# A change to a kernel

A Trainium2 kernel in raw Bass. Each change is traced through the code before it is run; then its result is given, and at the end why.

## The inputs

From the reference program:

~~~python
D_MODEL = 1024
BATCH = 1
SEQ = 256
DEPTH = 1
SSD_INNER = 2 * D_MODEL
SSD_HEAD_DIM = 64
SSD_HEADS = SSD_INNER // SSD_HEAD_DIM
SSD_GROUPS = 8
SSD_HEADS_PER_GROUP = SSD_HEADS // SSD_GROUPS
SSD_STATE = 128
SSD_CONV = 4
SSD_CHUNK = 128
SSD_CONV_DIM = SSD_INNER + 2 * SSD_GROUPS * SSD_STATE
SC_WIDTH = D_MODEL
SC_KERNEL = 3
N_EXPERTS = 64
TOP_K = 8
N_EXPERT_GROUPS = 8
TOPK_EXPERT_GROUPS = 4
D_EXPERT = 256
ROUTED_SCALE = 2.5
MOE_BLOCK = 128
LN_EPS = 1e-5
RMS_EPS = 1e-5
ALPHA = (2.0 * DEPTH) ** 0.25
BETA = (8.0 * DEPTH) ** -0.25
_IN_SIZES = (SSD_INNER, SSD_CONV_DIM, SSD_HEADS, SC_WIDTH, SC_WIDTH, SC_WIDTH, D_MODEL, D_MODEL)
IN_COLS = int(sum(_IN_SIZES))
IN_SPLITS = [int(v) for v in np.cumsum(_IN_SIZES)[:-1]]
DEPTH_2 = 2
HEAD_DIM = 64
FOX_HEADS = 8
FOX_WIDTH = FOX_HEADS * HEAD_DIM
POOL_GROUPS = 4
POOL_WINDOWS = (2, 4, 8, 16)
POOL_WIDTH = D_MODEL - FOX_WIDTH
POOL_GROUP_DIM = POOL_WIDTH // POOL_GROUPS
Q_BLOCK = 128
DECAY_LORA = 64
def setup_inputs(seed=0):
    out = dict(first_inputs(seed))
    for name, value in second_inputs(seed + 1).items():
        if name != "x":
            out[name + "_2"] = value
    return out
def setup_inputs(seed=0):
    import zlib
    import numpy as np
    out = dict(_drawn_inputs(seed))
    spreads = {}
    factors = {'ssd_conv_b': 8.0,
     'ssd_D': 7.569,
     'ssd_norm_w': 2.861,
     'hy_q_gain_2': 4.024,
     'hy_k_gain_2': 4.089,
     'rw_k_k_2': 6.462,
     'rw_ln_b_2': 6.932}
    for name, (base, spread) in spreads.items():
        noise = np.random.default_rng([zlib.crc32(name.encode()), seed]).standard_normal(out[name].shape)
        drawn = base * np.exp(spread * noise) if base else spread * noise
        out[name] = __import__('jax').numpy.asarray(drawn.astype(out[name].dtype))
    for name, factor in factors.items():
        out[name] = (out[name] * factor).astype(out[name].dtype)
    return out
~~~

## The kernel

This version passes the check below. Parts that the changes do not touch are left out, as marked.

~~~python
from contextlib import ExitStack
import concourse.bass as bass
from concourse import mybir
F32 = mybir.dt.float32
F32R = mybir.dt.float32r
ALU = mybir.AluOpType
ACT = mybir.ActivationFunctionType
AX_X = mybir.AxisListType.X
P = 128
T = 256
NT = T // P
D = 1024
KC = D // P
INNER = 2 * D
HEADS = 32
GROUPS = 8
HPG = HEADS // GROUPS
HD = 64
STATE = 128
XBC = INNER + 2 * GROUPS * STATE
EXPERTS = 64
# ... lines 22 to 29 left out
CH = 64
# ... lines 31 to 35 left out
SLOTS = 6
TW = 2048
BANKS = 8
R_BUFS = (3, 14)
TILE_STAGES = [("ada1", 12), ("z", 8), ("xbc", 16), ("sc", 12), ("gates", 8), ("ssd_out", 8), ("sc_out", 4),
# ... lines 41 to 59 left out
def gate_up_tile(e, half):
    return (3 * e - 1 if e else 0) + half
def down_tile(e, last=False):
    return 3 * e + (2 if last else 4)
TILES = starts(TILE_STAGES)
UNITS = starts(UNIT_STAGES)
# ... lines 66 to 72 stand in the diff
CONST = starts(CONST_COLS)
N_CONST = CONST["end"]
SSDP = starts([("dt_w", KC * HEADS), ("conv_w", 32 * 4), ("conv_b", 32), ("sc_w", KC * 3), ("norm_w", 16)])
ROWS1 = starts([("dt_bias", HEADS), ("A_log", HEADS), ("D", HEADS), ("router_bias", EXPERTS)])
P2 = starts([("mix_norm", 2 * KC), ("ffn_norm", 2 * KC), ("pool_scale", 4), ("mu", 6 * KC)])
ROWS2 = starts([("f_bias", FOX_H), ("q_gain", HD), ("k_gain", HD)])
def build(nc, a, out, dbg=None):
    with ExitStack() as ctx:
        ring_at = (nc.sbuf_base + 31) // 32 * 32
        ring = ctx.enter_context(nc.sbuf_tensor("ring", [P, SLOTS, TW], F32))
        ring_lo = nc.alloc_sbuf_tensor_at("ring_lo", [P, SLOTS, TW], F32R, offset=ring_at)
# ... lines 84 to 87 left out
        cst = ctx.enter_context(nc.sbuf_tensor("cst", [P, N_CONST], F32))
        small = ctx.enter_context(nc.sbuf_tensor("small", [P, 520], F32))
        twin_at = (nc.sbuf_base + 31) // 32 * 32
        twin = ctx.enter_context(nc.sbuf_tensor("twin", [P, TW], F32))
# ... lines 92 to 95 left out
        ps = ctx.enter_context(nc.psum_tensor("ps", [P, BANKS, 512], F32))
        sems = {}
        def sem(name):
            if name not in sems:
                sems[name] = ctx.enter_context(nc.semaphore(name))
            return sems[name]
        def buf(i, n=1):
            return arena[:, i * TW:(i + n) * TW]
        def rbuf(i, n=1):
            return arena_r[:, (i - R_BUFS[0]) * TW:(i - R_BUFS[0] + n) * TW]
        def tok(ap):
            return ap.rearrange("p (t n) -> p t n", t=NT)
        def feat(ap):
            return ap.rearrange("p (c t) -> p c t", t=T)
        def const(name, n=P):
            return cst[:, CONST[name]:CONST[name] + n]
        def heads(ap, w=HD):
            return ap.rearrange("p (h d) -> p h d", d=w)
        def spread(ap, n):
            return ap.unsqueeze(2).to_broadcast([ap.shape[0], ap.shape[1], n])
        def rows(ap, n):
            return ap.unsqueeze(1).to_broadcast([ap.shape[0], n, ap.shape[1]])
        small_at = starts([("c", 8), ("st", 24), ("mv", 4), ("ms", 2), ("sq", 32), ("rs", 32), ("dt", 64), ("dA", 64),
                           ("dec", 64), ("G", 2 * (EXPERTS + 1)), ("p2", 84), ("one", 1)])
        def sml(name, n, off=0):
            at = small_at[name] + off
            return small[:, at:at + n]
        gates = sml("G", 2 * (EXPERTS + 1))
        ident, le, gt, ones = const("ident"), const("le"), const("gt"), const("ones")
        def bank(stage, i):
            return (UNITS[stage] + i) % BANKS
        def use(stage, i):
            return (UNITS[stage] + i) // BANKS
        def pb(stage, i):
            return ps[:, bank(stage, i), :]
        def claim(pe, stage, i):
            if use(stage, i):
                pe.wait_ge(sem(f"ps_read{bank(stage, i)}"), use(stage, i))
        def filled(mm, stage, i):
            mm.then_inc(sem(f"ps_full{bank(stage, i)}"), 1)
        def full(eng, stage, i):
            eng.wait_ge(sem(f"ps_full{bank(stage, i)}"), use(stage, i) + 1)
        def was_read(eng, stage, i):
            eng.wait_ge(sem(f"ps_read{bank(stage, i)}"), use(stage, i) + 1)
        def all_read(eng, stage, n):
            for i in range(max(0, n - BANKS), n):
                was_read(eng, stage, i)
        def units_in_bank(n, b):
            return (n - b + BANKS - 1) // BANKS
        def slot(stage, i):
            return (TILES[stage] + i) % SLOTS
        def loaded(pe, stage, i, rounds=0):
            pe.wait_ge(sem(f"w_loaded{slot(stage, i)}"), ((TILES[stage] + i) // SLOTS + 1 + rounds) * 16)
        def used(mm, stage, i):
            mm.then_inc(sem(f"w_used{slot(stage, i)}"), 1)
        def splits(stage, i, rounds=0):
            s, n = slot(stage, i), i // SLOTS + 1
            for name, width in TILE_STAGES:
                if name == stage:
                    break
                if name in SPLIT:
                    n += sum((TILES[name] + m) % SLOTS == s for m in range(width))
            return n + rounds
        class Steps:
            def __init__(self, eng, order):
                self.eng, self.order, self.counts = eng, order, {}
            def __call__(self, ins, name=None):
                name = name or self.order
                self.counts[name] = self.counts.get(name, 0) + 1
                ins.then_inc(sem(name), 1)
                self.eng.wait_ge(sem(name), self.counts[name])
            def read(self, ins, stage, i):
                ins.then_inc(sem(f"ps_read{bank(stage, i)}"), 1)
                self.eng.wait_ge(sem(f"ps_read{bank(stage, i)}"), use(stage, i) + 1)
        for s in range(SLOTS):
            sem(f"w_loaded{s}")
            sem(f"w_used{s}")
            sem(f"w_hi{s}")
            sem(f"w_split{s}")
        block = ctx.enter_context(nc.Block())
        x = tok(buf(2))
        h_tok = tok(buf(3))
        hT = feat(buf(4))
        mod_shift, mod_scale = buf(0)[:, 0:D], buf(0)[:, D:2 * D]
        mod_gate = buf(1)[:, 0:D]
# ... lines 181 to 184 left out
        scv = feat(buf(11))
# ... lines 186 to 190 left out
        xs_tok = buf(3, 2).rearrange("p (t n) -> p t n", t=NT)
        y_q = buf(3, 2).rearrange("p (q n) -> p q n", n=HPG * HD)
        b_tok = buf(0)[:, 0:D].rearrange("p (g n) -> p g n", n=STATE)
        yT = feat(buf(9, 2))
# ... lines 195 to 198 left out
        ssd_e = b14[:, 0:1024].rearrange("p (s n) -> p s n", s=2)
        ssd_xdt = b14[:, 1024:1536].rearrange("p (s n) -> p s n", s=2)
# ... lines 201 to 207 stand in the diff
        hid = buf(5)[:, 0:512].rearrange("p (t n) -> p t n", t=NT)
# ... lines 209 to 214 stand in the diff
        def hi_of(stage, i):
            return w_hi[slot(stage, i)] if stage in EXPERTS_OF else high3[(TILES[stage] + i) % 3]
# ... lines 217 to 260 left out
        def sp_param(name, n):
            return ssdp[:, SSDP[name]:SSDP[name] + n]
        def row1(name, n):
            return rows1[:, ROWS1[name]:ROWS1[name] + n]
        @block.sync
        def _(sp):
            for s in range(SLOTS):
                sp.dma_start(ring[:, s, :], a["weights"][s]).then_inc(sem(f"w_loaded{s}"), 16)
            with sp.Fori(1, N_TILES // SLOTS) as r:
                for s in range(SLOTS):
                    sp.wait_ge(sem(f"w_used{s}"), r)
                    sp.dma_start(ring[:, s, :], a["weights"][r * SLOTS + s]).then_inc(sem(f"w_loaded{s}"), 16)
            for n in range(N_TILES // SLOTS * SLOTS, N_TILES):
                sp.wait_ge(sem(f"w_used{n % SLOTS}"), n // SLOTS)
                sp.dma_start(ring[:, n % SLOTS, :], a["weights"][n]).then_inc(sem(f"w_loaded{n % SLOTS}"), 16)
# ... lines 276 to 284 left out
        def _(pool):
            def row(dst, src):
                return pool.dma_start(dst, src.to_broadcast([P, src.shape[1]]))
# ... lines 288 to 303 stand in the diff
            pool.wait_ge(sem("dA_ready"), 1)
            pool.wait_ge(sem("rows1_in"), 16)
            was_read(pool, "dec", 0)
            def x_dt(q):
# ... lines 308 to 313 left out
                if t == 0:
                    if q >= 2:
                        full(pool, "ssd", 4 * (q - 2) + 3)
                    pool_step(pool.tensor_tensor(heads(ssd_xd[:, q % 2, :]), heads(ssd_xdt[:, q % 2, :]),
                                                 row_heads(sml("dec", HEADS), HD, g), ALU.mult), "ssd_xd")
            x_dt(0)
            for q in range(16):
# ... lines 321 to 333 stand in the diff
            pool.dma_start(sml("p2", 84), a["p2_params"]).then_inc(sem("p2_in"), 16)
            pool.dma_start(b15[:, 0:64], a["f_w"]).then_inc(sem("f_w_in"), 16)
# ... lines 336 to 339 left out
            pool.dma_start(buf(0, 2)[:, 0:KC * 288], a["lora1"]).then_inc(sem("lora1_in"), 16)
# ... lines 341 to 359 left out
        def _(pe):
            late = []
            def carry(mm):
                if late:
                    mm.then_inc(sem(late.pop(0)), 1)
                return mm
            def used_late(stage, i):
                late.append(f"w_used{slot(stage, i)}")
            def split(stage, i, rounds=0):
                pe.wait_ge(sem(f"w_split{slot(stage, i)}"), splits(stage, i, rounds))
            def three(dst, lhs, stage, tile, cols, start, stop):
                hi, lo = lhs
                w, rest = hi_of(stage, tile)[:, cols], ring_lo[:, slot(stage, tile), cols]
                head = pe.matmul(dst, hi, w, start=start, stop=False, skip_group_check=True)
                pe.matmul(dst, hi, rest, start=False, stop=False, skip_group_check=True)
                return head, pe.matmul(dst, lo, w, start=False, stop=stop, skip_group_check=True)
            def product_tok(stage, lhs, unit, tile, ready=None):
                for t in range(NT):
                    claim(pe, stage, unit + t)
                for half in range(2):
# ... lines 380 to 382 left out
                    for t in range(NT):
                        for k in range(4 * half, 4 * half + 4):
                            head, mm = three(pb(stage, unit + t), [part[:, k, tokens(t)] for part in lhs], stage,
                                             tile + half, slice((k % 4) * 512, (k % 4 + 1) * 512),
                                             k == 0, k == KC - 1)
                            if k == 4 * half and t == 0:
                                carry(head)
                        if half:
                            filled(mm, stage, unit + t)
# ... lines 392 to 423 stand in the diff
                for n, (lhs, rhs) in enumerate(pairs):
                    mm = pe.matmul(dst, lhs, rhs, start=(n == 0), stop=(n == len(pairs) - 1))
                    if n == 0 and len(pairs) > 1:
                        carry(mm)
                filled(mm, stage, unit)
            def turn(stage, unit, blocks):
# ... lines 430 to 440 left out
            def experts(stage):
                before, count = EXPERTS_BEFORE[stage], EXPERTS_OF[stage]
                def gate_up(e, j, rounds, t, warm):
                    if warm:
                        pe.wait_ge(sem(f"hid{t}"), before + e)
                    for k in range(KC):
# ... lines 447 to 449 left out
                        head, mm = three(ps[:, 4 + t, :], (hT_hi[:, k, tokens(t)], hT_lo[:, k, tokens(t)]),
# ... lines 451 to 467 left out
                def down(e, tile, rounds, t, first, last):
# ... lines 469 to 471 left out
                    for f in range(2):
                        for half in range(2):
                            fs = slice(f * P, (f + 1) * P)
                            head, mm = three(ps[:, 2 * t + half, :], (hidT_hi[:, t, fs], hidT_lo[:, t, fs]), stage, tile,
# ... lines 476 to 482 left out
                def step(e, j, rounds=0, first=False, second=False):
                    warm = not first or before > 0
                    gate_up(e, j, rounds, 0, warm)
                    if not first:
                        turn_hidden(e - 1, 1, warm)
                        down(e - 1, down_tile(j - 1), rounds, 0, second, False)
                    gate_up(e, j, rounds, 1, warm)
                    turn_hidden(e, 0, warm)
                    if not first:
                        down(e - 1, down_tile(j - 1), rounds, 1, second, False)
# ... lines 493 to 505 left out
            def modulation(stage):
                for u in range(6):
                    claim(pe, stage, u)
                    for k in range(KC):
                        if k % 4 == 0:
                            loaded(pe, stage, 2 * u + k // 4)
                        mm = pe.matmul(pb(stage, u), c_cols[:, k, :],
                                       ring[:, slot(stage, 2 * u + k // 4), (k % 4) * 512:(k % 4 + 1) * 512],
                                       start=(k == 0), stop=(k == KC - 1))
                        if k == 0:
                            carry(mm)
                        if k == 3:
                            used(mm, stage, 2 * u)
                    filled(mm, stage, u)
                    used_late(stage, 2 * u + 1)
            pe.wait_ge(sem("c_cols"), 1)
            modulation("ada1")
            pe.wait_ge(sem("const_in"), 16)
            pe.wait_ge(sem("h1_ready"), 1)
            turn_all("h1T", h_tok, KC)
            all_read(pe, "h1T", 4)
            for u in range(4):
                product_tok("z", (hT_hi, h1_lo), 2 * u, 2 * u)
            pe.wait_ge(sem("ssdp_in"), 16)
            for t in range(NT):
                small_product("dt", t, pb("dt", t)[:, 0:HEADS],
# ... lines 532 to 542 stand in the diff
            for i in range(2):
                turn("BT", i, [bF[:, 4 * i + c, 0:P] for c in range(4)])
            pe.wait_ge(sem("dA_ready"), 1)
# ... lines 546 to 558 left out
            for q in range(16):
# ... lines 560 to 569 left out
                if t == 0:
# ... lines 571 to 574 left out
                    small_product("ssd", 4 * q + 3, pb("ssd", 4 * q + 3)[:, 0:256], [(b_tok[:, g, :], ssd_xd[:, q % 2, :])])
                else:
                    was_read(pe, "ssd", 4 * g + 3)
# ... lines 578 to 595 stand in the diff
            modulation("ada2")
            pe.wait_ge(sem("h2_ready"), 1)
            turn_all("h2T", h_tok, KC)
            all_read(pe, "h2T", 4)
# ... lines 600 to 669 left out
            for n, stage in enumerate(("rw_r", "rw_k", "rw_v")):
                for u in range(2):
                    product_tok(stage, (variant_hi[n % 2], variant_lo[n % 2]), 2 * u, 2 * u,
                                ready=lambda half: pe.wait_ge(sem("variant_lo"), 2 * n + half + 1))
# ... lines 674 to 716 left out
            def inverses(batches):
                def unit(n, k):
# ... lines 719 to 780 left out
            for c in range(4):
                t, lo = c // 2, CH * (c % 2)
                rs, tk = slice(lo, lo + CH), slice(c * CH, (c + 1) * CH)
# ... lines 784 to 794 left out
                for b in range(2):
                    claim(pe, "seq", u + b)
                    first = True
                    for p in range(4 * b, 4 * b + 4):
                        if c:
                            pe.matmul(pb("seq", u + b)[rs, (p % 4) * P:(p % 4 + 1) * P], art[:, p, 1, tk],
                                      state[:, p, :], start=first, stop=False, skip_group_check=True)
                            first = False
                    for h in range(8 * b, 8 * b + 8):
# ... lines 804 to 806 left out
                        first = False
# ... lines 808 to 824 left out
            for u in range(2):
                product_tok("rw_o", (hT_hi, hT_lo), 2 * u, 2 * u)
            pe.wait_ge(sem("f1_ready"), 1)
            turn_all("f1T", h_tok, KC)
            all_read(pe, "f1T", 4)
# ... lines 830 to 835 stand in the diff
            def copy_units(stage, n, dst, func=ACT.Copy):
                for i in range(n):
                    full(act, stage, i)
                    step.read(fn(dst(i), pb(stage, i), func), stage, i)
            def scaled_feat(stage, dst, gain):
                for i in range(4):
                    full(act, stage, i)
                    for c in range(2):
# ... lines 844 to 853 stand in the diff
                for i in ((0, 1, 2) if u < 0 else (2 * u + 3, 2 * u + 4)):
                    if i < n:
                        round_tile(stage, i)
            def round_tiles(stage, *tiles):
                for i in tiles:
                    round_tile(stage, i)
            def hT_parts(stage, gain=None):
                for i in range(4):
                    full(act, stage, i)
                    if gain is None:
                        fn(rbuf(4)[:, i * 512:(i + 1) * 512], pb(stage, i), ACT.Copy).then_inc(sem("hT_hi"), 1)
                    else:
                        for c in range(2):
                            fn(hT_hi[:, 2 * i + c, :], pb(stage, i)[:, c * T:(c + 1) * T], ACT.Copy,
                               scale=gain[:, 2 * i + c:2 * i + c + 1]).then_inc(sem("hT_hi"), 1)
# ... lines 869 to 872 left out
            def experts(stage):
                before, count = EXPERTS_BEFORE[stage], EXPERTS_OF[stage]
# ... lines 875 to 877 left out
                def hidden(e, t, warm=True):
# ... lines 879 to 881 left out
                    fn(hidT_hi[:, t, :], ps[:, 6 + t, 0:T], ACT.Copy).then_inc(sem(f"hidT_hi{t}"), 1)
# ... lines 883 to 911 left out
                while rounded[0] <= min(tile + 3, TILES["ssd_out"] - TILES["z"] - 1):
# ... lines 913 to 926 left out
                round_until(projection_tile("xbc", j))
# ... lines 928 to 931 left out
                round_until(projection_tile("sc", 3 * j))
# ... lines 933 to 937 left out
                round_until(projection_tile("gates", j))
                full(act, "gates", j)
                step.read(fn((ga, gb)[j // 8][:, j % 8, :], pb("gates", j)[:, 0:T], ACT.Sigmoid), "gates", j)
            act.wait_ge(sem("const_in"), 16)
# ... lines 942 to 947 left out
            def decay_operand(q):
                t, g = q // GROUPS, q % GROUPS
                for h in range(HPG):
                    step(fn(ssd_v[:, q % 2, h, :], gt, ACT.Copy, scale=sml("dA", 1, t * HEADS + g * HPG + h)), "ssd_v")
            decay_operand(0)
# ... lines 953 to 958 stand in the diff
                        step.read(fn(ssd_state[:, q - 1, :], pb("ssd", 4 * q - 1)[:, 0:256], ACT.Copy), "ssd", 4 * q - 1)
                full(act, "ssd", 4 * q + 1)
                step.read(fn(ssd_e[:, q % 2, :], pb("ssd", 4 * q + 1), ACT.Exp), "ssd", 4 * q + 1)
                if q >= 1:
                    act.wait_ge(sem("ssd_y"), q)
                    step(fn(square_out, y_q[:, q - 1, :], ACT.Square, accum_out=sml("sq", 1, q - 1)))
            act.wait_ge(sem("ssd_y"), 16)
            step(fn(square_out, y_q[:, 15, :], ACT.Square, accum_out=sml("sq", 1, 15)), "ssd_squares")
            root(16)
# ... lines 968 to 981 stand in the diff
            hT_parts("h2T")
            for t in range(NT):
# ... lines 984 to 990 left out
            round_tile("hy_in", 2)
# ... lines 992 to 996 left out
            for i in range(10):
                if i == 4:
                    round_tile("hy_in", 7)
                    root(32)
                    round_tile("hy_in", 8)
                elif i % 2 == 0 and i:
                    round_ahead("hy_in", i // 2, 10)
                if i == 8:
                    act.wait_ge(sem(f"w_used{slot('hy_in', 7)}"), (TILES["hy_in"] + 7) // SLOTS + 1)
                    round_tile("hy_out", 0)
                    act.wait_ge(sem(f"w_used{slot('hy_in', 8)}"), (TILES["hy_in"] + 8) // SLOTS + 1)
                    round_tile("hy_out", 1)
# ... lines 1009 to 1033 left out
            round_tiles("hy_out", 2, 3)
            round_tiles("ffn0", 0, 1)
# ... lines 1036 to 1039 left out
            round_tile("rw_r", 2)
            scaled_feat("r0T", hT, p2("mix_norm", 8, 8))
            def round_variant(n):
                for half in range(2):
                    act.wait_ge(sem("variant"), 2 * n + half + 1)
                    at = slice(half * D, (half + 1) * D)
                    fn(rbuf(11 + n % 2)[:, at], buf(6 + n % 2)[:, at], ACT.Copy).then_inc(sem("variant_hi"), 1)
# ... lines 1047 to 1114 left out
            round_tile("rw_o", 0)
# ... lines 1116 to 1118 left out
            round_tiles("rw_o", 1, 2)
            round_ahead("rw_o", 0, 4)
            round_tiles("ffn1", 0, 1)
# ... lines 1122 to 1125 left out
        def _(dve):
            step = Steps(dve, "dve_order")
            ts, tt, stt = dve.tensor_scalar, dve.tensor_tensor, dve.scalar_tensor_tensor
            M, A, S = ALU.mult, ALU.add, ALU.subtract
# ... lines 1130 to 1134 left out
            def sums_done(stage, t):
                dve.wait_ge(sem(f"down_done{t}"), EXPERTS_BEFORE[stage] + EXPERTS_OF[stage])
# ... lines 1137 to 1148 left out
            def rms_norm(dst, src, name, tiles=range(NT)):
                moments(src, tiles)
                step(tt(sml("ms", 2), mv[:, :, 0], mv[:, :, 0], M))
                step(tt(sml("ms", 2), sml("ms", 2), mv[:, :, 1], A))
                step(ts(sml("sq", 2), sml("ms", 2), RMS_EPS_2, None, A), "root_asked")
# ... lines 1154 to 1165 stand in the diff
                tt(ring_lo[:, s, :], ring[:, s, :], hi_of(stage, i).bitcast(F32), S).then_inc(sem(f"w_split{s}"), 1)
            def rest_ahead(stage, u, n):
                for i in ((0, 1, 2) if u < 0 else (2 * u + 3, 2 * u + 4)):
                    if i < n:
                        rest_of_tile(stage, i)
            def rest_of_tiles(stage, *tiles):
                for i in tiles:
                    rest_of_tile(stage, i)
            hT_hi_seen = [0]
            def hT_parts(stage, gain=None, lo=13):
                for i in range(4):
                    chunks = 1 if gain is None else 2
                    hT_hi_seen[0] += chunks
                    dve.wait_ge(sem("hT_hi"), hT_hi_seen[0])
                    for c in range(chunks):
# ... lines 1181 to 1183 left out
                        else:
                            j = 2 * i + c
                            ins = stt(out=hT_lo[:, j, :], in0=pb(stage, i)[:, c * T:(c + 1) * T],
# ... lines 1187 to 1197 left out
            def experts(stage):
                before, count = EXPERTS_BEFORE[stage], EXPERTS_OF[stage]
# ... lines 1200 to 1207 left out
                def hidden(e, t):
                    dve.wait_ge(sem(f"hidT_hi{t}"), before + e + 1)
                    tt(hidT_lo[:, t, :], ps[:, 6 + t, 0:T], hidT_hi[:, t, :].bitcast(F32), S).then_inc(sem(f"hidT{t}"), 1)
# ... lines 1211 to 1230 left out
                hidden(count - 1, 1)
            step(dve.memset(sml("one", 1), 1.0))
            dve.wait_ge(sem("c_silu"), 1)
            step(dve.tensor_copy(c_cols, spread(sml("sq", 8), P)), "c_cols")
# ... lines 1235 to 1243 stand in the diff
            rest_of_tiles("z", 1, 2)
            for u in range(3):
                rest_ahead("z", u, 8)
# ... lines 1247 to 1283 left out
            for q in range(16):
                t, g = q // GROUPS, q % GROUPS
                hs, cols = slice(g * HPG, (g + 1) * HPG), slice(g * 256, (g + 1) * 256)
                full(dve, "ssd", 4 * q)
                step.read(tt(cb_masked[:, q % 2, :], pb("ssd", 4 * q)[:, 0:P], le, M), "ssd", 4 * q)
# ... lines 1289 to 1296 stand in the diff
                    step.read(tt(heads(carried), heads(pb("ssd", 4 * q + 3)[:, 0:256]), spread(dec2[:, 1, hs], HD), M),
                              "ssd", 4 * q + 3)
                    step(tt(carried, rest, carried, A))
                    rest = carried
                full(dve, "ssd", 4 * q + 2)
                step.read(tt(y_q[:, q, :], pb("ssd", 4 * q + 2)[:, 0:256], rest, A), "ssd", 4 * q + 2)
                step(tt(y_q[:, q, :], y_q[:, q, :], zs[:, t, cols], M), "ssd_y")
# ... lines 1304 to 1313 stand in the diff
            def rest_of_merged(j):
                dve.wait_ge(sem("hi_w_o"), j + 1)
                step(tt(hT_lo[:, j, :], ga[:, j, :], hT_hi[:, j, :].bitcast(F32), S), "lo_w_o")
            for j in range(8):
                full(dve, "sc_out", j)
                step.read(tt(gb[:, j, :], pb("sc_out", j)[:, 0:T], gb[:, j, :], M), "sc_out", j)
# ... lines 1320 to 1329 stand in the diff
                step.read(tt(b14[:, 0:512], pb("w_o", i), mod_gate[:, cols], M), "w_o", i)
                step(stt(out=x[:, t, cols], in0=x[:, t, cols], scalar=ALPHA, in1=b14[:, 0:512], op0=M, op1=A))
            layer_norm(x, x)
            dve.wait_ge(sem("ln1_in"), 16)
            step(tt(x, x, rows(buf(6)[:, 0:D], NT), M))
# ... lines 1335 to 1343 stand in the diff
            best = rt[:, 128:256].rearrange("p (q k) -> p q k", k=8)
            gs = rt[:, 256:272].rearrange("p (t g) -> p t g", t=NT)
            above, equal = rt[:, 272:336], rt[:, 336:400]
            rank, masked = rt[:, 400:408], rt[:, 408:536].rearrange("p (t e) -> p t e", t=NT)
            top, rest = rt[:, 536:544], rt[:, 544:608]
# ... lines 1349 to 1389 left out
            rest_of_tile("hy_in", 2)
# ... lines 1391 to 1411 left out
            rest_of_tile("hy_in", 7)
# ... lines 1413 to 1417 left out
            rest_of_tiles("hy_in", 8, 9)
            rest_of_tiles("hy_out", 0, 1)
# ... lines 1420 to 1441 left out
            rest_of_tiles("hy_out", 2, 3)
            rest_of_tiles("ffn0", 0, 1)
# ... lines 1444 to 1460 left out
            rest_of_tile("rw_r", 2)
# ... lines 1462 to 1465 left out
            for n, m in enumerate((0, 2, 3, 1, 4, 5)):
# ... lines 1467 to 1471 left out
                for half in range(2 if n < 3 else 0):
                    dve.wait_ge(sem("variant_hi"), 2 * n + half + 1)
# ... lines 1474 to 1521 left out
            for first in range(0, 16, WIDE):
# ... lines 1523 to 1538 left out
                for lv in range(6):
                    for n in batches:
                        z, u = n % WIDE, inv_unit(n, 6 + 2 * lv if lv < 5 else 15)
                        full(dve, "inv", u)
                        if lv < 4:
                            ins = dve.tensor_copy(inv_nT(z, lv + 1), two_heads(pb("inv", u)[:, 0:256]))
# ... lines 1545 to 1547 left out
            rest_of_tile("rw_o", 0)
# ... lines 1549 to 1603 left out
            rest_of_tiles("rw_o", 1, 2)
            rest_ahead("rw_o", 0, 4)
            rest_of_tiles("ffn1", 0, 1)
# ... lines 1607 to 1670 left out
    tok_tiles(v["w_o"][0])
# ... lines 1672 to 1692 left out
    def cols(m):
        m = np.atleast_2d(m)
        return m.reshape(m.shape[0], -1, P).transpose(2, 0, 1).reshape(P, -1)
# ... lines 1696 to 1732 left out
~~~

## The check

Each version is built for the chip and then run in the instruction-level simulator with its race detector on. The run must end, and the outputs must be finite and agree with the reference within bounds. A version can fail by a data race, a semaphore race, a deadlock, NaN or inf, wrong values, a read of memory that it has not written, or a refusal by the build. The simulator fills memory that was never written with NaN and refuses most reads of bytes that still belong to an earlier tile.

## Change 1, to the kernel above

~~~diff
--- before.py
+++ after.py
@@ -66,7 +66,7 @@
 N_TILES = TILES["end"]
 EXPERTS_BEFORE = {"moe": 0, "ffn0": EXPERTS + 1, "ffn1": EXPERTS + 1 + D_FF // F_E}
 EXPERTS_OF = {"moe": EXPERTS + 1, "ffn0": D_FF // F_E, "ffn1": D_FF // F_E}
-SPLIT = ("z", "xbc", "sc", "gates", "w_o", "moe", "hy_in", "hy_out", "ffn0", "rw_r", "rw_k", "rw_v", "rw_o", "ffn1")
+SPLIT = ("z", "xbc", "sc", "gates", "ssd_out", "sc_out", "w_o", "moe", "hy_in", "hy_out", "ffn0", "rw_r", "rw_k", "rw_v", "rw_o", "ffn1")
 NEXT = {"moe": "hy_in", "ffn0": "rw_r"}
 CONST_COLS = [("ident", P), ("le", P), ("gt", P), ("ones", P), ("neg", P), ("low", P), ("rw", 2 * P),
               ("two", P), ("ind", 2), ("before", 64)]
@@ -201,7 +201,7 @@
         ssd_xd = b14[:, 1536:2048].rearrange("p (s n) -> p s n", s=2)
         cb_masked = b15[:, 1128:1384].rearrange("p (s n) -> p s n", s=2)
         y_part = b15[:, 1384:1896].rearrange("p (s n) -> p s n", s=2)
-        carried = twin[:, 0:256]
+        carried = buf(0)[:, D + 256:D + 512]
         square_out = buf(0)[:, D:D + 256]
         rt_scores = b14[:, 0:128].rearrange("p (t e) -> p t e", t=NT)
         rt = b14[:, 128:2048]
@@ -209,6 +209,8 @@
         sg = buf(5)[:, 512:1024].rearrange("p (t n) -> p t n", t=NT)
         hidT_hi, hidT_lo = (rbuf(5)[:, o:o + 512].rearrange("p (t n) -> p t n", t=NT) for o in (1024, 1536))
         hT_hi, hT_lo = feat(rbuf(4)), feat(rbuf(13))
+        y_hi, y_lo = feat(rbuf(9, 2)), feat(rbuf(5, 2))
+        scv_hi, scv_lo = feat(rbuf(3)), feat(rbuf(11))
         h1_lo = feat(rbuf(3))
         w_hi = [rbuf(i) for i in (9, 10, 11, 12, 7, 8)]
         high3 = [high[:, 0, :], high[:, 1, :], twin_r[:, :]]
@@ -288,16 +290,17 @@
             pool.dma_start(sml("c", 8), a["c"]).then_inc(sem("c_in"), 16)
             pool_step = Steps(pool, "pool_order")
             pool.dma_start(x, a["x"][0].rearrange("(t p) n -> p t n", p=P)).then_inc(sem("x_in"), 16)
-            pool.dma_start(cst[:], a["consts"]).then_inc(sem("const_in"), 16)
             row(buf(5, 2)[:, 0:3 * D], a["b_ada"][:, 0:3 * D]).then_inc(sem("b_ada1_in"), 16)
             pool.dma_start(ssdp, a["ssd_params"]).then_inc(sem("ssdp_in"), 16)
             pool.dma_start(b15[:, 616:1128], a["router_w"]).then_inc(sem("router_in"), 16)
             row(rows1, a["rows1"]).then_inc(sem("rows1_in"), 16)
-            for i in range(TILES["xbc"] - TILES["z"], TILES["ssd_out"] - TILES["z"]):
-                pool.wait_ge(sem(f"w_hi{slot('z', i)}"), splits("z", i))
-                s = slot("z", i)
-                pool.tensor_tensor(ring_lo[:, s, :], ring[:, s, :], hi_of("z", i).bitcast(F32),
-                                   ALU.subtract).then_inc(sem(f"w_split{s}"), 1)
+            def rest_of_tiles(stage, n, first=0):
+                for i in range(first, n):
+                    s = slot(stage, i)
+                    pool.wait_ge(sem(f"w_hi{s}"), splits(stage, i))
+                    pool.tensor_tensor(ring_lo[:, s, :], ring[:, s, :], hi_of(stage, i).bitcast(F32),
+                                       ALU.subtract).then_inc(sem(f"w_split{s}"), 1)
+            rest_of_tiles("z", TILES["ssd_out"] - TILES["z"], TILES["xbc"] - TILES["z"])
             def row_heads(name, width, g):
                 return spread(name[:, g * HPG:(g + 1) * HPG], width)
             all_read(pool, "xsT", 8)
@@ -321,13 +324,20 @@
                 t, g = q // GROUPS, q % GROUPS
                 if q < 15:
                     x_dt(q + 1)
+                if t == 0:
+                    continue
                 if q >= 2:
                     pool.wait_ge(sem("ssd_y"), q - 1)
                 pool_step(pool.tensor_tensor(heads(y_part[:, q % 2, :]), heads(xs_tok[:, t, g * 256:(g + 1) * 256]),
                                              row_heads(row1("D", HEADS), HD, g), ALU.mult), "ssd_skip")
+            rest_of_tiles("ssd_out", 3)
             pool.wait_ge(sem("ssd_y"), 16)
             row(buf(7, 2)[:, 0:3 * D], a["b_ada"][:, 3 * D:6 * D]).then_inc(sem("b_ada2_in"), 16)
+            rest_of_tiles("ssd_out", TILES["sc_out"] - TILES["ssd_out"], 3)
+            rest_of_tiles("sc_out", TILES["w_o"] - TILES["sc_out"])
+            all_read(pool, "ssd_out", 8)
             row(buf(6), a["ln1"]).then_inc(sem("ln1_in"), 16)
+            rest_of_tiles("w_o", 4)
             pool.wait_ge(sem("x1_ready"), 1)
             row(buf(6), a["ln2"]).then_inc(sem("ln2_in"), 16)
             pool.wait_ge(sem("x2_ready"), 1)
@@ -392,32 +402,23 @@
                     if not half:
                         used(mm, stage, tile)
                 used_late(stage, tile + 1)
-            def product_feat(stage, rhs, unit, tile):
-                loaded(pe, stage, tile)
-                for c in range(2):
-                    claim(pe, stage, unit + c)
-                    for k in range(KC):
-                        mm = pe.matmul(pb(stage, unit + c)[:, 0:T],
-                                       ring[:, slot(stage, tile), k * 256 + c * P:k * 256 + (c + 1) * P], rhs(k),
-                                       start=(k == 0), stop=(k == KC - 1))
-                        if k == 0:
-                            carry(mm)
-                    filled(mm, stage, unit + c)
-                used_late(stage, tile)
-            def split_feat(stage, unit, tile):
+            def feat_sum(stage, unit, tile, parts, cols):
+                claim(pe, stage, unit)
+                dst = pb(stage, unit)[:, 0:T]
+                hi, lo = parts
+                count = hi.shape[1]
+                for k in range(count):
+                    w, rest = hi_of(stage, tile)[:, cols(k)], ring_lo[:, slot(stage, tile), cols(k)]
+                    head = pe.matmul(dst, w, hi[:, k, :], start=(k == 0), stop=False)
+                    pe.matmul(dst, w, lo[:, k, :], start=False, stop=False)
+                    mm = pe.matmul(dst, rest, hi[:, k, :], start=False, stop=(k == count - 1))
+                    if k == 0:
+                        carry(head)
+                filled(mm, stage, unit)
+            def product_feat(stage, parts, unit, tile):
                 split(stage, tile)
                 for c in range(2):
-                    claim(pe, stage, unit + c)
-                    dst = pb(stage, unit + c)[:, 0:T]
-                    for k in range(KC):
-                        cols = slice(k * 256 + c * P, k * 256 + (c + 1) * P)
-                        w, rest = hi_of(stage, tile)[:, cols], ring_lo[:, slot(stage, tile), cols]
-                        head = pe.matmul(dst, w, hT_hi[:, k, :], start=(k == 0), stop=False)
-                        pe.matmul(dst, w, h1_lo[:, k, :], start=False, stop=False)
-                        mm = pe.matmul(dst, rest, hT_hi[:, k, :], start=False, stop=(k == KC - 1))
-                        if k == 0:
-                            carry(head)
-                    filled(mm, stage, unit + c)
+                    feat_sum(stage, unit + c, tile, parts, lambda k: slice(k * 256 + c * P, k * 256 + (c + 1) * P))
                 used_late(stage, tile)
             def small_product(stage, unit, dst, pairs):
                 claim(pe, stage, unit)
@@ -532,11 +533,11 @@
                               [(part[:, k, tokens(t)].bitcast(F32), sp_param("dt_w", 256)[:, k * HEADS:(k + 1) * HEADS])
                                for k in range(KC) for part in (hT_hi, h1_lo)])
             for n in range(16):
-                split_feat("xbc", 2 * n, n)
+                product_feat("xbc", (hT_hi, h1_lo), 2 * n, n)
             for n in range(12):
-                split_feat("sc", 2 * n, n)
+                product_feat("sc", (hT_hi, h1_lo), 2 * n, n)
             for n in range(8):
-                split_feat("gates", 2 * n, n)
+                product_feat("gates", (hT_hi, h1_lo), 2 * n, n)
             pe.wait_ge(sem("xbc_act"), 32)
             for i in range(8):
                 turn("xsT", i, [xsF[:, 4 * (i % 4) + c, tokens(i // 4)] for c in range(4)])
@@ -578,18 +579,17 @@
                     small_product("ssd", 4 * q + 3, pb("ssd", 4 * q + 3)[:, 0:256],
                                   [(cF[:, g, tokens(1)], ssd_state[:, g, :])])
             for i in range(8):
-                if i % 4 == 0:
-                    pe.wait_ge(sem("y_ready"), i // 4 + 1)
+                if i % 2 == 0:
+                    pe.wait_ge(sem("y_ready"), i // 2 + 1)
                 turn("yT", i, [xs_tok[:, t, (2 * i + c) * P:(2 * i + c + 1) * P] for c in range(2) for t in range(NT)])
             all_read(pe, "yT", 8)
             for j in range(8):
-                loaded(pe, "ssd_out", j)
-                small_product("ssd_out", j, pb("ssd_out", j)[:, 0:T],
-                              [(ring[:, slot("ssd_out", j), k * P:(k + 1) * P], yT[:, k, :]) for k in range(16)])
+                split("ssd_out", j)
+                feat_sum("ssd_out", j, j, (y_hi, y_lo), lambda k: slice(k * P, (k + 1) * P))
                 used_late("ssd_out", j)
-            all_read(pe, "sc", 24)
+            pe.wait_ge(sem("scv_lo"), 1)
             for n in range(4):
-                product_feat("sc_out", lambda k: scv[:, k, :], 2 * n, n)
+                product_feat("sc_out", (scv_hi, scv_lo), 2 * n, n)
             pe.wait_ge(sem("lo_w_o"), 8)
             for u in range(2):
                 product_tok("w_o", (hT_hi, hT_lo), 2 * u, 2 * u)
@@ -830,6 +830,7 @@
             experts("ffn1")
         @block.scalar
         def _(act):
+            act.dma_start(cst[:], a["consts"]).then_inc(sem("const_in"), 16)
             step = Steps(act, "act_order")
             fn = act.activation
             roots = [0]
@@ -844,10 +845,10 @@
                         ins = fn(dst[:, 2 * i + c, :], pb(stage, i)[:, c * T:(c + 1) * T], ACT.Copy,
                                  scale=gain[:, 2 * i + c:2 * i + c + 1])
                         step(ins) if c == 0 else step.read(ins, stage, i)
-            def round_tile(stage, i, rounds=0):
+            def round_tile(stage, i, rounds=0, turn=False):
                 loaded(act, stage, i, rounds)
                 s = slot(stage, i)
-                if stage not in EXPERTS_OF and i >= 3:
+                if turn or (stage not in EXPERTS_OF and i >= 3):
                     act.wait_ge(sem(f"w_used{slot(stage, i - 3)}"), (TILES[stage] + i - 3) // SLOTS + 1)
                 fn(hi_of(stage, i), ring[:, s, :], ACT.Copy).then_inc(sem(f"w_hi{s}"), 1)
             def round_ahead(stage, u, n):
@@ -953,6 +954,8 @@
             for q in range(16):
                 if q < 15:
                     decay_operand(q + 1)
+                if q in (9, 11, 13):
+                    round_tile("ssd_out", (q - 9) // 2, turn=True)
                 if q >= 1:
                     if q <= 8:
                         full(act, "ssd", 4 * q - 1)
@@ -968,14 +971,17 @@
             for i in range(8):
                 full(act, "yT", i)
                 for c in range(2):
-                    ins = fn(yT[:, 2 * i + c, :], pb("yT", i)[:, c * T:(c + 1) * T], ACT.Copy,
-                             scale=sp_param("norm_w", 16)[:, 2 * i + c:2 * i + c + 1])
-                    step(ins) if c == 0 else step.read(ins, "yT", i)
-            round_ahead("w_o", -1, 4)
+                    fn(y_hi[:, 2 * i + c, :], pb("yT", i)[:, c * T:(c + 1) * T], ACT.Copy,
+                       scale=sp_param("norm_w", 16)[:, 2 * i + c:2 * i + c + 1]).then_inc(sem("y_hi"), 1)
+            round_tiles("ssd_out", 3, 4)
+            act.wait_ge(sem(f"ps_full{bank('yT', 7)}"), use("yT", 7) + 1)
+            fn(rbuf(3), buf(11), ACT.Copy).then_inc(sem("scv_hi"), 1)
+            round_tiles("ssd_out", *range(5, TILES["w_o"] - TILES["ssd_out"] + 2))
             for j in range(8):
                 act.wait_ge(sem("merged"), j + 1)
                 fn(hT_hi[:, j, :], ga[:, j, :], ACT.Copy).then_inc(sem("hi_w_o"), 1)
-            round_ahead("w_o", 0, 4)
+            round_tile("w_o", 2, turn=True)
+            round_tile("w_o", 3)
             root(2)
             root(2)
             round_tiles("moe", 0, 1)
@@ -1154,12 +1160,15 @@
                 inverse_root(2)
                 step(ts(dst[:, 0, :], src[:, 0, :], sml("rs", 1, 0), None, M))
                 step(ts(dst[:, 1, :], src[:, 1, :], sml("rs", 1, 1), None, M), name)
-            def modulation(stage, bias, dsts):
+            def modulation(stage, bias, name):
                 for u in range(6):
+                    if u == 4:
+                        step(ts(mod_scale, mod_scale, 1.0, None, A))
+                        step(tt(h_tok, h_tok, rows(mod_scale, NT), M))
+                        step(tt(h_tok, h_tok, rows(mod_shift, NT), A), name)
                     full(dve, stage, u)
-                    step.read(tt(dsts[u // 2][:, (u % 2) * 512:(u % 2 + 1) * 512], pb(stage, u),
-                                 bias[:, u * 512:(u + 1) * 512], A), stage, u)
-                step(ts(mod_scale, mod_scale, 1.0, None, A))
+                    step.read(tt((mod_shift, mod_scale, mod_gate)[u // 2][:, (u % 2) * 512:(u % 2 + 1) * 512],
+                                 pb(stage, u), bias[:, u * 512:(u + 1) * 512], A), stage, u)
             def rest_of_tile(stage, i, rounds=0):
                 s = slot(stage, i)
                 dve.wait_ge(sem(f"w_hi{s}"), splits(stage, i, rounds))
@@ -1235,9 +1244,7 @@
             dve.wait_ge(sem("x_in"), 16)
             layer_norm(h_tok, x)
             dve.wait_ge(sem("b_ada1_in"), 16)
-            modulation("ada1", buf(5, 2), (mod_shift, mod_scale, mod_gate))
-            step(tt(h_tok, h_tok, rows(mod_scale, NT), M))
-            step(tt(h_tok, h_tok, rows(mod_shift, NT), A), "h1_ready")
+            modulation("ada1", buf(5, 2), "h1_ready")
             rest_of_tile("z", 0)
             full(dve, "h1T", 3)
             hT_parts("h1T", lo=3)
@@ -1289,8 +1296,11 @@
                 was_read(dve, "ssd", 4 * q + 1)
                 step(tt(ssd_s[:, q % 2, :, :], heads(ssd_e[:, q % 2, :], P), rows(cb_masked[:, q % 2, :], HPG), M),
                      "ssd_scores")
-                dve.wait_ge(sem("ssd_skip"), q + 1)
                 rest = y_part[:, q % 2, :]
+                if t == 0:
+                    step(tt(heads(rest), heads(xs_tok[:, 0, cols]), spread(row1("D", HEADS)[:, hs], HD), M))
+                else:
+                    dve.wait_ge(sem("ssd_skip"), q - 7)
                 if t == 1:
                     was_read(dve, "dec", 1)
                     full(dve, "ssd", 4 * q + 3)
@@ -1304,10 +1314,19 @@
             dve.wait_ge(sem("ssd_squares"), 1)
             step(ts(sml("sq", 16), sml("sq", 16), 1.0 / 256, EPS, M, A), "root_asked")
             inverse_root(16)
-            for half in range(2):
-                y_4 = y_q.rearrange("p (t g) n -> p t g n", t=NT)[:, :, 4 * half:4 * half + 4, :]
-                rs_4 = sml("rs", 16).rearrange("p (t g) -> p t g", t=NT)[:, :, 4 * half:4 * half + 4]
-                step(tt(y_4, y_4, rs_4.unsqueeze(3).to_broadcast([P, NT, 4, 256]), M), "y_ready")
+            for g in range(0, GROUPS, 2):
+                y_2 = y_q.rearrange("p (t g) n -> p t g n", t=NT)[:, :, g:g + 2, :]
+                rs_2 = sml("rs", 16).rearrange("p (t g) -> p t g", t=NT)[:, :, g:g + 2]
+                step(tt(y_2, y_2, rs_2.unsqueeze(3).to_broadcast([P, NT, 2, 256]), M), "y_ready")
+            for i in range(8):
+                dve.wait_ge(sem("y_hi"), 2 * i + 2)
+                for c in range(2):
+                    j = 2 * i + c
+                    ins = stt(out=y_lo[:, j, :], in0=pb("yT", i)[:, c * T:(c + 1) * T],
+                              scalar=sp_param("norm_w", 16)[:, j:j + 1], in1=y_hi[:, j, :].bitcast(F32), op0=M, op1=S)
+                    step(ins) if c == 0 else step.read(ins, "yT", i)
+            dve.wait_ge(sem("scv_hi"), 1)
+            step(tt(rbuf(11), buf(11), rbuf(3).bitcast(F32), S), "scv_lo")
             for j in range(8):
                 full(dve, "ssd_out", j)
                 step.read(tt(ga[:, j, :], pb("ssd_out", j)[:, 0:T], ga[:, j, :], M), "ssd_out", j)
@@ -1320,10 +1339,7 @@
                 step(tt(ga[:, j, :], ga[:, j, :], gb[:, j, :], A), "merged")
                 if j:
                     rest_of_merged(j - 1)
-                if j in (2, 4, 6):
-                    rest_of_tile("w_o", j // 2 - 1)
             rest_of_merged(7)
-            rest_ahead("w_o", 0, 4)
             for i in range(4):
                 cols, t = slice(i // 2 * 512, i // 2 * 512 + 512), i % 2
                 full(dve, "w_o", i)
@@ -1335,9 +1351,7 @@
             step(tt(x, x, rows(buf(6)[:, D:2 * D], NT), A), "x1_ready")
             layer_norm(h_tok, x)
             dve.wait_ge(sem("b_ada2_in"), 16)
-            modulation("ada2", buf(7, 2), (mod_shift, mod_scale, mod_gate))
-            step(tt(h_tok, h_tok, rows(mod_scale, NT), M))
-            step(tt(h_tok, h_tok, rows(mod_shift, NT), A), "h2_ready")
+            modulation("ada2", buf(7, 2), "h2_ready")
             hT_parts("h2T")
             rest_of_tiles("moe", 0, 1)
             biased = rt[:, 0:128].rearrange("p (t e) -> p t e", t=NT)
~~~

### Trace

1. Hunks in order.
   - `SPLIT` gains `ssd_out` and `sc_out`.
   - `carried` moves from `twin` to `buf(0)[:, D+256:D+512]`.
   - New views: `y_hi` (rbuf 9, 10), `y_lo` (5, 6), `scv_hi` (3), `scv_lo` (11).
   - Pool: the consts DMA leaves; `rest_of_tiles` covers `ssd_out`, `sc_out` and `w_o`; the skip product runs only for t = 1; `ln1` waits for `ssd_out` reads.
   - PE: `feat_sum`/`product_feat` use three products; `y_ready` has four steps; a `scv_lo` wait replaces `all_read(pe, "sc", 24)`.
   - ACT: consts DMA, `turn` flag, roundings at q = 9, 11, 13, `y_hi`, `scv_hi`, and `w_o` rounding rearranged.
   - DVE: `modulation` signals early; it also does the t = 0 skip, `y_lo` and `scv_lo`, and loses the `w_o` rests.

2. Tile numbers: z 12, xbc 20, sc 36, gates 48, ssd_out 56, sc_out 64, w_o 68, moe 84. `high3[n % 3]` gives 56 to `twin_r`, 57 and 58 to the two halves of `high`. Would tile 56 destroy `carried` in `twin`? Its new address is in the old `mod_scale` area, beside `square_out` at D:D+256, so these two do not overlap. `b_tok` ends at D. Other SSD views are in lines left out.

3. Does rounding free its high buffer properly? At q = 9, i = 0, `slot("ssd_out", -3)` is tile 53, slot 5, wait value 53//6+1 = 9. Tile 53 is the previous user of that buffer (53 % 3 = 2). At q = 11 the wait is for tile 54, slot 0, value 10. At q = 13 it is tile 55, slot 1, value 10. The pool's subtraction precedes `w_split`, and PE needs that before its use, so `w_used` covers both readers.

4. Can those waits be met? Tile 53's late increment rides the head of tile 54, and 54's that of 55. Tile 55 is gates' last tile, so its increment stays in `late` until a later `carry`. `small_product` carries only when `len(pairs) > 1`. The printed SSD products have one pair. The bodies of `turn` (430 to 440), the `dec` part and lines 560 to 574 are left out. If none carries, the increment would come only at `ssd_out` 0, after all of SSD, and ACT would stop at q = 13. The printed lines cannot establish that; many multi-matmul groups lie between, and any one of them that carries suffices. It stays an open risk.

5. Skip product. For q = 0..7 DVE writes `y_part[q % 2]` itself. Pool's first is q = 8, after `ssd_y` ≥ 7, which says q = 6, the last user of half 0, is finished. DVE waits `ssd_skip` 1 at q = 8 and 8 at q = 15, matching eight increments. Does DVE see `xs_tok`? `was_read(dve, "ssd", 4q+1)` follows ACT's in-order `step` waits, so ACT copies are ordered; DVE copies would be ordered by its own waits. The writer's own line is not printed. `y_q[:, q]` occupies the columns of `xs_tok` for the same q, and is written after `rest` is formed.

6. Normalized y. Each `y_2` covers groups g and g+1 in both token tiles; PE turns i = g, g+1 after `y_ready` i//2+1: values 1, 2, 3, 4 for i = 0, 2, 4, 6. `turn` i reads chunks 2i and 2i+1, which is group i. This matches.

7. ACT writes two `y_hi` parts per unit without releasing the bank. DVE waits 2i+2 (2 for i = 0, 8 for i = 3, 16 for i = 7), then reads the same bank, and its `step.read` releases it. ACT and DVE never read one yT bank together: ACT has finished unit i. The Trainium skill's PSUM page counts two reading engines on one bank and quadrant as a collision, and this wait prevents it. The `stt` has one PSUM input and an SBUF pointer scalar, which the PSUM access rules allow.

8. Does `y_lo` hit live data in buffers 5 and 6? Earlier code loaded `ln1` into `buf(6)` after `ssd_y` 16, so that half was free then; `y_lo` comes later. Buffer 5's last use is not printed. `ln1` now waits `all_read(pool, "ssd_out", 8)`, and a read unit 7 means PE finished with `y_lo`. PE's `all_read(pe, "yT", 8)` orders both `y_hi` and `y_lo`, since DVE waits on each step.

9. `scv_hi` overwrites buffer 3, home of the transposed y. ACT waits for yT unit 7 full, hence all PE reads are over; DVE's last `y_q` writes preceded them. `scv_lo` is an elementwise in-place subtraction after `scv_hi`. PE waits `scv_lo` 1, and through it `scv_hi`. DVE or ACT authorship of `scv` lies before the SSD on either queue, so the removed `all_read(pe, "sc", 24)` is covered transitively.

10. Circular waits after the SSD. Rounding tile 3 needs `ssd_out` 0 used, carried by head 1; tile 4 needs 1, carried by head 2. Tiles 0 to 2 are already rounded and Pool splits them right after its loop, without an ACT wait. PE claims only yT banks, which DVE has released using `y_hi`. So ACT reaches `scv_hi`, and DVE reaches its `ssd_out` reads. The range is 5..13, thus `w_o` 0 and 1 included. i = 10 needs tile 7, carried by `sc_out` 0; i = 13 needs `sc_out` 2, carried by head 3 on unit 6. That bank needs `ssd_out` 6 read, in a DVE loop with no ACT wait. All eight `sc_out` units fit in eight banks, so PE never needs `merged` here.

11. `w_o` 2 with `turn=True` waits for `sc_out` 3, carried by the first `w_o` head. That head needs `lo_w_o` 8, given after `hi_w_o` 8, which ACT posts before this rounding. `w_o` 3 waits for `w_o` 0, released in half 0. Pool gets all four `w_hi` counts. Calling with stage `ssd_out` and i = 12 selects tile 68, same slot and same sixth as `("w_o", 0)`; `splits` for the consumers counts every preceding increment now that both stages are in `SPLIT`.

12. Early `h1_ready`/`h2_ready`. At u = 4 both halves of scale and shift are written. Could something overwrite bias before u = 4, 5 read it? For ada1, z work needs DVE's later `rest_of_tile("z", 0)`. For ada2, cols 2048:3072 are in `buf(8)`, target of the slot-5 expert rounding. ACT's `hT_parts("h2T")` no longer implies bias reads, but PE's `all_read(pe, "h2T", 4)` needs DVE's later reads; the ACT lines behind it are left out. The printed moe 0, 1 roundings go to 9 and 10.

13. Moved consts DMA: one increment of 16 on `const_in`, issued from ACT, with the existing PE and ACT waits. `feat_sum` has f32r operands on both sides, each written through an f32r view. `carry(head)` and `filled` attach to different matmuls, one increment each.

14. No printed line shows a fault. The riskiest access is the rounding of tiles 56 to 58 into `twin_r` and `high` during the SSD, closed by `carried`'s move and `if turn or ...: act.wait_ge(...)`. The remaining doubt is the carrier for tile 55's increment, a possible deadlock in unprinted code. The forecast is that the version passes.

Verdict before the run: it passes the check (chance of passing: 72 in 100).

### Result

The version passed the check.

## Why change 1 passed

A near version failed with a data race:

~~~text
RaceCondition: Single-core race (core 0)
WRITE(twin) without proper synchronization with prior op WRITE(twin_r_51) which is Activation instruction #199, but this WRITE is only synchronized with Activation instructions through #193.
Prior Instruction I-8556 : ACT Activation wait:S[w_used5]>=9 out=[dt.float32r@twin_r_51_set:[[2048, 128], [1, 2048]]] in=[dt.float32@ring_set+4096:[[12288, 128], [1, 2048]], 0, 1, 0] func=ActivationFunctionType.Copy  update:S[w_hi2]++1
[cut]
~~~

From that version to this one (the hunks that bear on the fault; 7 others are left out):

~~~diff
--- before.py
+++ after.py
@@ -202,5 +202,5 @@
         cb_masked = b15[:, 1128:1384].rearrange("p (s n) -> p s n", s=2)
         y_part = b15[:, 1384:1896].rearrange("p (s n) -> p s n", s=2)
-        carried = twin[:, 0:256]
+        carried = buf(0)[:, D + 256:D + 512]
         square_out = buf(0)[:, D:D + 256]
         rt_scores = b14[:, 0:128].rearrange("p (t e) -> p t e", t=NT)
~~~

From q = 8 on, DVE writes `carried` on every trip, while ACT now runs `round_tile("ssd_out", (q - 9) // 2, turn=True)` at q = 9, 11 and 13. Tile 56 has 56 % 3 = 2, so `high3` gives it `twin_r[:, :]`, all 2048 columns of `twin`. The deciding line is `carried = buf(0)[:, D + 256:D + 512]`: it lies after `b_tok` (up to D) and `square_out` (D to D + 256).

The near version kept `carried = twin[:, 0:256]`. Its message names that tile: `ring_set+4096` is slot 2 (2 × 2048), 56 % 6 = 2 gives `w_hi2`, and `S[w_used5]>=9` is the wait for tile 53. The unsynchronized `WRITE(twin)` is DVE's write of `carried` at q = 8, as the instruction numbers show. DVE's waits reached Activation instruction #193 and the rounding is #199; counting back from #199 gives four `ssd_v` copies (#195 to #198), one Square (#194) and the `Exp` of q = 8 (#193), whose read DVE awaits at q = 8. The `w_used` wait orders ACT against PE's reads of the old tile, but says nothing about DVE's scratch in the same bytes. Before this change `ssd_out` was not rounded at all, so nothing wrote `twin_r` during the SSD loop.

The rule comes from the message and the code: two names over one memory need a semaphore between overlapping writes by two engines. The near diff's 7 other hunks are not printed; they are left out as not bearing on the fault.

On a chip. No chip run of this version is shown, and a pass in the simulator leaves that open.

The trace in hindsight. Steps 2 and 3 decided it: tile 56 in `twin_r`, `carried` moved away, and slot 5 with value 9, as the message prints. Step 10 says "without an ACT wait"; false, `rest_of_tiles` has `pool.wait_ge(sem(f"w_hi{s}"), splits(stage, i))`, which ACT's roundings at q = 9, 11 and 13 meet. Step 9 calls buffer 3 "home of the transposed y"; it holds half of `y_q`, the source of the transposes, whose result goes to `y_hi` and `y_lo`. Step 11's "same sixth" is unclear: it holds for the ring round, 68 // 6 = 11, while the high buffer is one of three, 68 % 3 = 2. Step 4 rested on left-out carriers, and the pass settles that tile 55's increment arrives in the simulator. Steps 5, 8, 9 and 12 also leaned on unprinted lines (writers of `xs_tok` and `scv`, buffer 5's last use, ACT after `h2T`); the race detector reported nothing there.

To carry over. When a rounding or prefetch is moved into an earlier phase, compute which physical buffer each tile index selects and look for scratch held under another name in those bytes; a wait for the previous tile's reader does not order that scratch.
